# A change to a kernel

A Trainium2 kernel in raw Bass. Each change is traced through the code before it is run; then its result is given, and at the end why.

## The inputs

From the reference program:

~~~python
D_MODEL = 1024
BATCH = 1
SEQ = 256
DEPTH = 2
N_A_LAYERS = DEPTH // 2
N_B_LAYERS = DEPTH - N_A_LAYERS
N_META = 16
EPS = 1e-6
NEG_INF = -1e30
D_FF = 2816
GLA_HEADS = 4
GLA_DK = D_MODEL // 2 // GLA_HEADS
GLA_DV = D_MODEL // GLA_HEADS
GLA_QK = GLA_HEADS * GLA_DK
GLA_V = GLA_HEADS * GLA_DV
GLA_RANK = 16
GLA_TAU = 16.0
GLA_IN = 2 * GLA_QK + 2 * GLA_V + GLA_RANK
CHUNK = 64
N_Q_HEADS = 16
N_KV_HEADS = 4
HEAD_DIM = 64
GROUP = N_Q_HEADS // N_KV_HEADS
WINDOW = 128
ROT_DIM = HEAD_DIM // 4
ROPE_THETA = 500000.0
DEPTH_2 = 1
HG_HEADS = 4
HG_DK = 128
HG_DV = 128
HG_KEY_WIDTH = HG_HEADS * HG_DK
HG_WIDTH = HG_HEADS * HG_DV
HG_CHUNK = 64
MB_HEADS = 8
MB_DH = 64
MB_WIDTH = MB_HEADS * MB_DH
MB_BLOCK = 256
MB_TOPK = 3
MB_QCHUNK = 16
REL_BUCKETS = 32
REL_MAX_DIST = 128
N_GROUPS = 4
EXPERTS_PER_GROUP = 8
N_EXPERTS = N_GROUPS * EXPERTS_PER_GROUP
TOP_K = 2
EXPERT_HIDDEN = 512
MOE_BLOCK = 128
DN_ALPHA = (2.0 * DEPTH_2) ** 0.25
DN_BETA = (8.0 * DEPTH_2) ** -0.25
def setup_inputs(seed=0):
    out = dict(first_inputs(seed))
    for name, value in second_inputs(seed + 1).items():
        if name != "x":
            out[name + "_2"] = value
    return out
def setup_inputs(seed=0):
    import zlib
    import numpy as np
    out = dict(_drawn_inputs(seed))
    spreads = {}
    factors = {'gla_norm': 2.706,
     'kv_norm': 3.182,
     'swa_sinks': 8.0,
     'b_in_2': 8.0,
     'lb_logits_2': 7.995,
     'hg_norm_g_2': 3.565,
     'rel_bias_2': 3.22,
     'b_group_2': 38.335,
     'b_expert_2': 24.197,
     'ln2_b_2': 2.809}
    for name, (base, spread) in spreads.items():
        noise = np.random.default_rng([zlib.crc32(name.encode()), seed]).standard_normal(out[name].shape)
        drawn = base * np.exp(spread * noise) if base else spread * noise
        out[name] = __import__('jax').numpy.asarray(drawn.astype(out[name].dtype))
    for name, factor in factors.items():
        out[name] = (out[name] * factor).astype(out[name].dtype)
    return out
~~~

## The kernel

This version passes the check below. Parts that the changes do not touch are left out, as marked.

~~~python
from contextlib import ExitStack
import numpy as np
import concourse.bass as bass
from concourse import mybir
F32 = mybir.dt.float32
F32R = mybir.dt.float32r
I32 = mybir.dt.int32
U32 = mybir.dt.uint32
ALU = mybir.AluOpType
ACT = mybir.ActivationFunctionType
AX = mybir.AxisListType.X
P = 128
D = 1024
KT = D // P
SEQ = 256
META = 16
TA = SEQ + META
# ... lines 18 to 22 left out
RANK = 16
NEG = -1e30
ALPHA = float(2.0 ** 0.25)
NE, EH = 32, 512
# ... lines 27 to 32 stand in the diff
OUT_UNIT = FT * P
HALF = OUT_UNIT // 2
EXP_UNITS = 6
C_COLS = {}
for _name, _n in (("ident", P), ("ones", P), ("rot", P), ("pairmask", P), ("upper", P), ("iota", 2 * SLOTS),
                  ("reset_g", TA), ("reset_h", SEQ), ("cos", TA), ("sin", TA),
                  ("swa0", P + META), ("swa1", SEQ + META), ("ninf", SEQ), ("onehot", 384)):
    C_COLS[_name] = (sum(n for _, n in C_COLS.values()), _n)
NC_COLS = sum(n for _, n in C_COLS.values())
LEVELS = [64, 32, 16, 8, 4, 2, 1, 0]
P_COLS = {}
for _name, _n in (("gains", 96), ("kv_norm", KT), ("b_gate", GH), ("gla_norm", 2), ("w_lr", KT * RANK),
                  ("w_gate", GH * GDK), ("b_in", 44), ("lb_logits", 8), ("hg_norm", 4), ("ln1_g", KT), ("ln1_b", KT),
                  ("w_route", KT * 36), ("b_route", 36), ("rel_bias", 8), ("sinks", 32)):
    P_COLS[_name] = (sum(n for _, n in P_COLS.values()), _n)
NP_COLS = sum(n for _, n in P_COLS.values())
def constants():
    c = {k: np.zeros((P, n), np.float32) for k, (_, n) in C_COLS.items()}
# ... lines 51 to 91 left out
        first, self.n = self.n, self.n + n
# ... lines 93 to 95 left out
        self.banks, self.base = banks, {b: uses[b] for b in banks}
        for i in range(n):
            uses[banks[i % len(banks)]] += 1
    def at(self, i, it=0, body=0):
        b = self.banks[i % len(self.banks)]
        return b, self.base[b] + i // len(self.banks) + it * (body // len(self.banks))
def two_blocks(nc, xT, w_units, w_out_units, w_gate_up, w_down, table, levels, params, rows, out):
    ctx = ExitStack()
    with ctx:
# ... lines 105 to 119 left out
        small = sb("small", [P, 320])
        cst = sb("cst", [P, NC_COLS])
# ... lines 122 to 126 left out
        with before_moe as early:
# ... lines 128 to 135 left out
            arena = eb("arena", [P, ARENA])
# ... lines 137 to 142 left out
        def C(name, a=0, b=None, parts=slice(0, P)):
            at, n = C_COLS[name]
            return cst[parts, at + a:at + (n if b is None else b)]
        def W(name, a=0, b=None, parts=slice(0, P)):
            at, n = P_COLS[name]
            return par[parts, at + a:at + (n if b is None else b)]
# ... lines 149 to 151 left out
        place = [0]
        def room(n):
            at = place[0]
            place[0] += n
            assert place[0] <= ARENA, place[0]
            return arena[:, at:at + n]
        w_route = hw[:, 0:KT * 36]
# ... lines 159 to 164 stand in the diff
        s_krot = arena[:, 2 * FT * TA + 2 * TA:2 * FT * TA + 4 * TA]
        g_v = room(2 * D)
        g_vm = room(D)
        g_r = zg
        g_b = room(GH * TA)
        g_att = g_b
        g_sq = room(2 * GH * TA)
        g_e1, g_e2 = g_sq[:, 0:GH * TA], g_sq[:, GH * TA:2 * GH * TA]
        g_o = room(KT * TA)
        g_e0, g_k = g_o[:, 0:GH * TA], g_o[:, GH * TA:2 * GH * TA]
        g_kw, g_q = room(GH * TA), room(GH * TA)
        g_kwT = room(GH * 384)
        g_s = room(GH * 4 * GDV)
        g_dec = room(GH * 4)
        g_lr = room(TA)
        place[0] = 0
# ... lines 181 to 188 stand in the diff
        b_p = room(8 * SEQ)
        b_kf, b_q = b_p[:, 0:4 * SEQ], b_p[:, 4 * SEQ:8 * SEQ]
        b_b, b_e, b_qk = (room(4 * SEQ) for _ in range(3))
        b_bo, b_sq = b_b, b_qk
        b_v, b_mv = room(2 * 512), room(2 * 512)
        b_mq, b_mk = room(4 * SEQ), room(4 * SEQ)
        b_bias = room(8 * SEQ)
        b_att = room(3 * 512)
# ... lines 197 to 203 stand in the diff
            place[0] += n
            assert place[0] <= moe.shape[1], place[0]
            return moe[:, at:at + n]
# ... lines 207 to 210 left out
        for name, n in (("lg", 72), ("gl", 8), ("gt", 8), ("g1", 8), ("ge", 8), ("em", 64), ("tmp", 64), ("tmp2", 64), ("o1", 64),
                        ("o2", 64), ("gtop", 2), ("top1", 2), ("top2", 2), ("place", 2), ("ev", 2), ("pg", 2),
# ... lines 213 to 230 left out
        b_br = arena[:, 2 * FT * TA:2 * FT * TA + 8 * 384]
# ... lines 232 to 234 left out
        full = [sem(f"full{b}") for b in range(8)]
        evac = [sem(f"evac{b}") for b in range(8)]
# ... lines 237 to 250 left out
        q_roped, neg_max, exp_made, p_ready = (sem(n) for n in ("q_roped", "neg_max", "exp_made", "p_ready"))
# ... lines 252 to 264 left out
        MAIN = [0, 1, 2, 3]
# ... lines 266 to 270 left out
        def tiles(name, banks, n):
            plan[name] = Tiles(uses, banks, n)
        tiles("stat0", [7], 1)
        tiles("rconst", [6], 1)
        tiles("bias", [4, 5], 8)
        ffn_plan(0)
        tiles("stat1", [7], 1)
        tiles("stat2", [7], 1)
        tiles("lr", [4], 1)
        plan["r"] = (units.take(4), Tiles(uses, MAIN, 8))
        tiles("gate", [4, 5, 6, 7], 4)
        plan["v"] = (units.take(4), Tiles(uses, MAIN, 12))
        plan["k"] = (units.take(2), Tiles(uses, MAIN, 4))
        plan["q"] = (units.take(2), Tiles(uses, MAIN, 4))
        tiles("att", [0, 1, 2, 3], 4)
        tiles("kwT", [4, 5, 6, 7], 4)
        tiles("kv", list(range(8)), 12)
        tiles("o", list(range(8)), 8)
        tiles("gst", MAIN, 4)
        plan["gout"] = (units.take(4), Tiles(uses, MAIN, 8))
        tiles("stat3", [7], 1)
        tiles("stat4", [7], 1)
        ffn_plan(1)
        tiles("stat5", [7], 1)
        tiles("stat6", [7], 1)
        plan["ks"] = (units.take(1), Tiles(uses, MAIN, 2))
        tiles("krot", [4, 5], 2)
        plan["vs"] = (units.take(1), Tiles(uses, [2, 3, 0], 3))
        ffn_plan(2)
        tiles("stat7", [7], 1)
# ... lines 301 to 308 stand in the diff
        tiles("stat10", [7], 1)
        ffn_plan(3)
        tiles("stat11", [7], 1)
        SECTIONS = ["z", "hq", "ga", "gb", "hgate", "mq", "mk", "hi", "mv"]
        for name in SECTIONS:
            n_units = 4 if name in ("ga", "gb") else 2
            plan[name] = (units.take(n_units), Tiles(uses, MAIN, 2 * n_units))
        tiles("lvl", [4, 5, 6, 7], 16)
# ... lines 317 to 324 stand in the diff
        plan["wo"] = (units.take(4), Tiles(uses, [0, 1, 2], 8))
        tiles("route", [3], 1)
        tiles("xtok", [4, 5, 6, 7], 4)
        tiles("pos", [5], 1)
        tiles("cnt", [6], 1)
        N_UNITS = units.n
        tiles("e_gather", [4], 1)
        tiles("e_gather_2", [5], 1)
# ... lines 333 to 335 left out
        u, row, orow = 0, 0, 0
        for key, val in plan.items():
            if not isinstance(val, tuple):
                continue
            n = {"out": KT, "in": FT}.get(key.rstrip("0123"), None)
            first = val[0]
            nxt = min([v[0] for v in plan.values() if isinstance(v, tuple) and v[0] > first] + [N_UNITS])
            n = nxt - first
            if key.startswith("out"):
                runs.append((1, orow, first, n))
                orow += n
            elif runs and runs[-1][0] == 0 and runs[-1][2] + runs[-1][3] == first:
                runs[-1] = (0, runs[-1][1], runs[-1][2], runs[-1][3] + n)
                row += n
            else:
                runs.append((0, row, first, n))
                row += n
        is_out = [False] * N_UNITS
        for kind, _, first, n in runs:
# ... lines 355 to 363 left out
        def _(sp):
# ... lines 365 to 372 left out
            for kind, row, first, n in runs:
                head = RAW if first == 0 else 0
                for j in range(head):
                    load(kind, row + j, first + j)
                if head:
                    sp.dma_start(cst[:, :], table).then_inc(consts_in, 16)
                row, first, n = row + head, first + head, n - head
# ... lines 380 to 406 left out
        def _(pool):
# ... lines 408 to 421 left out
            for i in range(8):
                src = bias_rows[i, 127:127 + P * 383].rearrange("(p n) -> p n", p=P)[:, 0:SEQ]
                pool.dma_start(b_bias[:, i * SEQ:(i + 1) * SEQ], src).then_inc(bias_in, 16)
            pool.dma_start(b_lv, levels).then_inc(levels_in, 16)
            pool.dma_start(b_rows, rows[:, 0:1024]).then_inc(rows_in, 16)
# ... lines 427 to 430 left out
            pool.dma_start(m_g, rows[:, 1024:2048]).then_inc(ln2_in, 16)
            pool.dma_start(m_b, rows[:, 2048:3072]).then_inc(ln2_in, 16)
# ... lines 433 to 442 left out
        def _(pe):
            def mm(out_ap, lhsT, rhs, start, stop):
                return nc.tensor.matmul(out_ap, lhsT, rhs, start=start, stop=stop, skip_group_check=True)
            def turn(out_ap, in_ap):
                k = in_ap.shape[0]
                return nc.tensor.transpose(out_ap, in_ap, C("ident", 0, k, slice(0, k)))
            def free(t):
                if not isinstance(t[1], int) or t[1] > 0:
                    pe.wait_ge(evac[t[0]], t[1])
                return ps[t[0]]
            def taken(t):
                pe.wait_ge(evac[t[0]], t[1] + 1)
# ... lines 455 to 458 left out
            def three(out_ap, hi, lo, moving_hi, moving_lo, start, stop):
                first = mm(out_ap, hi, moving_hi, start, False)
                mm(out_ap, hi, moving_lo, False, False)
                return first, mm(out_ap, lo, moving_hi, False, stop)
            def project_as_made(u, T, i, src, w, x_base):
                ts = [T.at(i), T.at(i + 1)]
                cs = [arrive(u, j) for j in range(2)]
                banks = [free(t) for t in ts]
                for k in range(KT):
                    x = slice(k * TA, k * TA + w)
                    pe.wait_ge(x_ready, x_base + k + 1)
                    for j in range(2):
                        first, m = three(banks[j][:, 0:w], part(w_hi, cs[j], k * P, P), part(w_lo, cs[j], k * P, P),
                                         src[0][:, x], src[1][:, x], k == 0, k == KT - 1)
                        if (k, j) in ((0, 0), (KT - 1, 1)):
                            first.then_inc(half_begun, 1)
                        if k == KT - 1:
                            m.then_inc(full[ts[j][0]], 1)
            def project(u, T, i, src, w, it=0, body=0, kt=KT, n_tiles=2, at=0, x_base=None, between=None):
# ... lines 478 to 480 left out
                for j in range(n_tiles):
# ... lines 482 to 485 left out
                    for k in range(kt):
# ... lines 487 to 490 left out
                        first, m = three(bank[:, 0:w], part(w_hi, c, a, P), part(w_lo, c, a, P),
                                         src[0][:, x], src[1][:, x], k == 0, k == kt - 1)
                        if j % (n_tiles // 2) == 0 and k == 0:
                            first.then_inc(half_begun, 1)
# ... lines 495 to 497 left out
            def project_tokens(u, T, i, src, spans, between=None):
                for j, (a, n) in enumerate(spans):
                    t = T.at(i + j)
                    bank = free(t)
                    for k in range(KT):
# ... lines 503 to 505 left out
                        first, m = three(bank[0:n, 0:256], src[0][:, x], src[1][:, x],
                                         part(w_hi, c, k % 4 * 256, 256), part(w_lo, c, k % 4 * 256, 256),
                                         k == 0, k == KT - 1)
                        if (j, k) in ((0, 0), (len(spans) - 1, 4)):
                            first.then_inc(half_begun, 1)
# ... lines 511 to 518 left out
            def stat_end(n, w):
                t = plan[f"stat{n}"].at(0)
                pe.wait_ge(sq_made, 8 * (n // 2 + 1))
                mm(ps[t[0]][:, 0:w], C("ones"), sq[:, 1, 0:w], False, True).then_inc(full[t[0]], 1)
# ... lines 523 to 536 left out
            X, HID = (x_hi, x_lo), (hid_hi, hid_lo)
            def ffn(n, x_base, w, between=None):
# ... lines 539 to 545 left out
                for j in range(KT):
# ... lines 547 to 550 left out
                    for k in range(FT):
# ... lines 552 to 559 left out
                        first, m = three(bank[:, 0:w], part(w_hi, c, a, P), part(w_lo, c, a, P),
                                         hid_hi[:, x], hid_lo[:, x], k == 0, k == FT - 1)
                        if k % (FT // 2) == 0:
                            first.then_inc(half_begun, 1)
                    m.then_inc(full[t[0]], 1)
                stat_end(2 * G_INDEX[n] + 1, w)
            def first_stat():
# ... lines 567 to 569 left out
                for i in range(8):
                    t = plan["bias"].at(i)
                    bank = free(t)
                    mm(bank[:, 0:384], W("rel_bias", i, i + 1, slice(0, 32)).to_broadcast([32, P]),
                       C("onehot", 0, 384, slice(0, 32)), True, True).then_inc(full[t[0]], 1)
# ... lines 575 to 615 left out
            for i in range(GH):
# ... lines 617 to 620 left out
                turn(bank[0:META, 256:384], g_kw[:, i * TA + SEQ:(i + 1) * TA]).then_inc(full[t[0]], 1)
            for i in range(GH):
                taken(plan["kwT"].at(i))
                T = plan["kv"]
# ... lines 625 to 648 left out
            for i in range(GH):
                taken(plan["o"].at(2 * i + 1))
                t = plan["gst"].at(i)
                bank = free(t)
                mm(bank[:, 0:TA], C("ones"), tile(g_sq, 2 * i, TA), True, False)
                mm(bank[:, 0:TA], C("ones"), tile(g_sq, 2 * i + 1, TA), False, True).then_inc(full[t[0]], 1)
            u0, T = plan["gout"]
            for j in range(4):
                project(u0 + j, T, 2 * j, X, TA, x_base=None if j else 16,
                        between=(lambda: stat_begin(3, TA)) if j == 3 else None)
# ... lines 659 to 663 left out
            project_tokens(u0, T, 0, HID, ((0, P), (P, P), (SEQ, META)), lambda: stat(6, TA, True))
            for i in range(2):
                taken(plan["ks"][1].at(i))
                t = plan["krot"].at(i)
                bank = free(t)
                mm(bank[:, 0:TA], C("rot"), tile(s_kraw, i, TA), True, True).then_inc(full[t[0]], 1)
            ffn(2, 40, SEQ)
            u0, T = plan["sq"]
            def rotate(j):
                for i in (2 * j, 2 * j + 1):
                    taken(plan["sq"][1].at(i))
                    t = plan["qrot"].at(i)
                    bank = free(t)
                    mm(bank[:, 0:SEQ], C("rot"), s_q[:, i * SEQ:(i + 1) * SEQ], True, True).then_inc(full[t[0]], 1)
            for j in range(4):
                project(u0 + j, T, 2 * j, X, SEQ, x_base=None if j else 48,
                        between=(lambda: stat(8, SEQ)) if j == 1 else None)
# ... lines 681 to 735 stand in the diff
                        between=(lambda: stat_begin(9, SEQ)) if j == 3 else None)
            stat_end(9, SEQ)
            ffn(3, 64, SEQ, lambda: stat(10, SEQ))
            def level(n):
                if n == 0:
                    taken(plan["hq"][1].at(3))
                if LEVELS[n]:
                    pe.wait_ge(lvl_ready, n + 1)
                for p in range(2):
                    t = plan["lvl"].at(2 * n + p)
                    bank = free(t)
# ... lines 747 to 771 left out
            bank = free(t)
# ... lines 773 to 779 left out
            taken(plan["cross"].at(0))
            taken(plan["hi"][1].at(3))
            for i in range(4):
                t = plan["ho"].at(i)
                bank = free(t)
                v0, v1 = b_v[:, i * P:(i + 1) * P], b_v[:, 512 + i * P:512 + (i + 1) * P]
                mm(bank[:, 0:P], v0, b_att[:, i * P:(i + 1) * P], True, False)
                mm(bank[:, P:SEQ], v1, b_att[:, 512 + i * P:512 + (i + 1) * P], False, False)
                mm(bank[:, P:SEQ], v0, b_att[:, 1024 + i * P:1024 + (i + 1) * P], False, True).then_inc(full[t[0]], 1)
            for i in range(4):
                taken(plan["ho"].at(i))
# ... lines 791 to 806 stand in the diff
                    project(u0 + j, T, 4 * j, X, SEQ, kt=4, n_tiles=4, at=at, x_base=None if j else 80 + at)
            u0, T = plan["wo"]
            t_route = plan["route"].at(0)
            def tokens(m):
                taken(T.at(m))
                x_tiles = [plan["xtok"].at(2 * p + m // 4) for p in range(2)]
                if m == 0:
                    free(t_route)
                for p in range(2):
                    if m % 4 == 0:
                        free(x_tiles[p])
                    xs = h[:, m * TA + p * P:m * TA + (p + 1) * P]
                    x = turn(ps[x_tiles[p][0]][:, m % 4 * P:(m % 4 + 1) * P], xs)
# ... lines 820 to 830 left out
            for j in range(4):
                project(u0 + j, T, 2 * j, X, SEQ, x_base=None if j else 88,
                        between=(lambda: tokens_2(2)) if j == 3 else None)
# ... lines 834 to 850 left out
            mm(bank[:, 32:64], C("ones"), M0, False, True).then_inc(full[t[0]], 1)
# ... lines 852 to 854 left out
            mm(bank[:, 0:32], C("ones"), M1, False, True).then_inc(full[t[0]], 1)
# ... lines 856 to 862 left out
            def combine():
                for p in range(2):
                    for n in range(2):
                        hs = slice(64 * n, 64 * n + 64)
# ... lines 867 to 919 left out
            for half, name in enumerate(("e_gather", "e_gather_2")):
                t = plan[name].at(0)
                gather(free(t), half).then_inc(full[t[0]], 1)
# ... lines 923 to 932 left out
        def _(act):
            chain, ahead = [0], [0]
            def did(ins):
                ins.then_inc(act_chain, 1)
                chain[0] += 1
            def own():
                act.wait_ge(act_chain, chain[0])
            def filled(t):
                act.wait_ge(full[t[0]], t[1] + 1)
                return ps[t[0]]
            def split_half(u, j, it=0, filled_since=False):
# ... lines 944 to 948 left out
                nc.scalar.activation(part(w_hi, c, 0, n), raw_slot(u, j * n, n), ACT.Copy).then_inc(hi_made, 1)
# ... lines 950 to 960 left out
            def high(m, src, w, dst=x_hi, **scale):
                nc.scalar.activation(tile(dst, m, w), src, ACT.Copy, **scale).then_inc(xhi_made, 1)
# ... lines 963 to 1052 left out
            nc.scalar.activation(g_e2, g_e1, ACT.Ln, bias=C("ones", 0, 1)).then_inc(soft_made, 1)
# ... lines 1054 to 1065 left out
            for i in range(8):
# ... lines 1067 to 1069 left out
                nc.scalar.activation(tile(g_o, i, TA), bank[:, 0:TA], ACT.Copy, scale=W("gla_norm", i % 2, i % 2 + 1))\
# ... lines 1071 to 1087 left out
            for i, n in enumerate((P, P, META)):
                t = plan["vs"][1].at(i)
                nc.scalar.activation(vs[0:n, i, :], filled(t)[0:n, 0:256], ACT.Copy, scale=small[0:n, 256 + i:257 + i])\
                    .then_inc(evac[t[0]], 1)
            split_to(plan["in2"][0] + 1)
            ffn(2, 7, SEQ)
            operands(8, SEQ, lambda m: gain(8, m))
# ... lines 1095 to 1134 stand in the diff
            root_stat(10, SEQ)
            ffn(3, 11, SEQ)
            for m in range(KT):
# ... lines 1138 to 1170 left out
            for i in range(4):
                t = plan["ho"].at(i)
                bank = filled(t)
                nc.scalar.activation(b_sq[:, i * SEQ:(i + 1) * SEQ], bank[:, 0:SEQ], ACT.Square)
# ... lines 1175 to 1181 stand in the diff
            nc.scalar.activation(small[:, LN_STD], small[:, LN_MV + 1:LN_MV + 4:2], ACT.Sqrt, bias=small[:, 265:266])\
                .then_inc(ln_std, 1)
            act.wait_ge(x_scale, 1)
# ... lines 1185 to 1197 left out
            for half, name in enumerate(("e_gather", "e_gather_2")):
                t = plan[name].at(0)
                nc.scalar.activation(m_xT[:, half * 512:(half + 1) * 512], filled(t)[:, :], ACT.Copy)\
                    .then_inc(evac[t[0]], 1)
            with act.Fori(0, n_pairs) as pair:
                for s in range(2):
# ... lines 1204 to 1208 left out
                    if s == 1:
                        act.wait_ge(full[4], E_BASE[4] + b)
                        nc.scalar.activation(m_xT[:, 0:512], ps[4][:, :], ACT.Copy).then_inc(evac[4], 1)
                    act.wait_ge(full[6], E_BASE[6] + b + 1)
                    nc.scalar.activation(m_hT, ps[6][:, 0:256], ACT.Copy).then_inc(ht_made, 1)
                    nc.scalar.activation(m_pT, ps[6][:, 256:512], ACT.Copy).then_inc(evac[6], 1)
                    if s == 1:
                        act.wait_ge(full[4], E_BASE[4] + b + 1)
                        nc.scalar.activation(m_xT[:, 512:1024], ps[4][:, :], ACT.Copy).then_inc(evac[4], 1)
# ... lines 1218 to 1228 left out
        def _(dve):
            chain, ahead, stds, highs, sums, turns = [0], [0], [0], [0], [0], [0]
            v = nc.vector
            def did(ins):
                ins.then_inc(dve_chain, 1)
                chain[0] += 1
                return chain[0]
            def own(c=None):
                dve.wait_ge(dve_chain, chain[0] if c is None else c)
            def then(ins):
                did(ins)
                own()
            def filled(t):
                dve.wait_ge(full[t[0]], t[1] + 1)
                return ps[t[0]]
# ... lines 1244 to 1340 left out
            def ffn_in(n, w):
                u0, T = plan[f"in{n}"]
                def hidden(j, it):
                    tg, tu = T.at(2 * j, it, 4), T.at(2 * j + 1, it, 4)
                    at = it * (2 * TA) + j * TA
                    cols = slice(at, at + w) if isinstance(it, int) else bass.ds(at, w)
# ... lines 1347 to 1356 left out
                    low_part((hid_hi[:, cols], hid_lo[:, cols]), x).then_inc(hid_made, 1)
# ... lines 1358 to 1461 left out
            for i in range(GH):
# ... lines 1463 to 1467 left out
                v.tensor_tensor(g_att[0:META, i * TA + SEQ:(i + 1) * TA], bank[0:META, SEQ:TA],
                                C("pairmask", 0, META, slice(0, META)), ALU.mult).then_inc(evac[t[0]], 1)
# ... lines 1470 to 1520 left out
            for i in range(2):
                t = plan["krot"].at(i)
                bank = filled(t)
                v.tensor_tensor(tile(s_krot, i, TA), bank[:, 0:TA], C("sin"), ALU.mult).then_inc(evac[t[0]], 1)
                mine(t)
                mine(plan["ks"][1].at(i))
                then(v.tensor_tensor(kT[:, i, :], tile(s_kraw, i, TA), C("cos"), ALU.mult))
# ... lines 1528 to 1534 left out
            def rotate(i):
# ... lines 1536 to 1540 left out
                did(v.tensor_tensor(q, q, C("cos", 0, SEQ), ALU.mult))
                v.tensor_tensor(x, bank[:, 0:SEQ], C("sin", 0, SEQ), ALU.mult).then_inc(evac[t[0]], 1)
                own()
                mine(t)
                v.tensor_tensor(q, q, x, ALU.add).then_inc(q_roped, 1)
            for j in range(4):
# ... lines 1547 to 1551 left out
                if j == 1:
                    turn_back(SEQ)
                if j:
                    rotate(2 * j - 2)
# ... lines 1556 to 1575 stand in the diff
                        then(v.tensor_scalar(small[:, at:at + 4], small[:, at:at + 4], -1.0, None, ALU.mult))
                        v.tensor_tensor(small[:, at + 4:at + 8], small[:, at:at + 4], sk, ALU.add).then_inc(neg_max, 1)
# ... lines 1578 to 1599 stand in the diff
            residual("sout", 9, SEQ, lambda m: gain(10, m))
            sum_squares(SEQ)
            split_to(plan["in3"][0] + 1)
            inverse_rms(10, SEQ)
            ffn_in(3, SEQ)
            residual("out3", 11, SEQ, per=1)
            did(v.tensor_tensor(w_route.rearrange("p (k n) -> p k n", k=KT), W("w_route").rearrange("p (k n) -> p k n", k=KT),
                                W("ln1_g").rearrange("p (k a) -> p k a", a=1).to_broadcast([P, KT, 36]), ALU.mult))
            dve.wait_ge(bias_in, 8 * 16)
            for i in range(8):
                last = v.tensor_tensor(b_bias[:, i * SEQ:(i + 1) * SEQ], b_bias[:, i * SEQ:(i + 1) * SEQ], C("ninf"), ALU.add)
            did(last)
            did(v.memset(b_att[:, 0:1024], 0.0))
            for i in range(4):
# ... lines 1614 to 1618 left out
                did(v.tensor_scalar(k, k, small[:, 244 + i:245 + i], None, ALU.mult))
# ... lines 1620 to 1624 left out
            for i in range(4):
                did(v.tensor_tensor_scan(b_b[:, i * SEQ:(i + 1) * SEQ], C("reset_h"), b_e[:, i * SEQ:(i + 1) * SEQ],
# ... lines 1627 to 1629 left out
            def merge(n):
                for p in range(2):
                    t = plan["lvl"].at(2 * n + p)
                    bank = filled(t)
                    mask = b_lv[:, n * P:(n + 1) * P].bitcast(U32).rearrange("p (a s) -> p a s", a=1).to_broadcast([P, 4, P])
                    v.copy_predicated(b_att[:, p * 512:(p + 1) * 512].rearrange("p (a s) -> p a s", a=4), mask,
                                      bank[:, :].rearrange("p (a s) -> p a s", a=4)).then_inc(evac[t[0]], 1)
            for n in range(8):
# ... lines 1638 to 1656 left out
                did(v.tensor_tensor(w3[:, :, 0, :], k3[:, :, 0, :], d3[:, :, 0, :], ALU.mult))
# ... lines 1658 to 1666 left out
            v.tensor_copy(b_att[:, 1024:1536], filled(t)[:, :]).then_inc(evac[t[0]], 1)
# ... lines 1668 to 1679 left out
            def finish_head(i):
# ... lines 1681 to 1683 left out
                then(v.reciprocal(r, r))
                mine(plan["hgate"][1].at(i))
                o = b_a[:, i * SEQ:(i + 1) * SEQ]
# ... lines 1687 to 1696 stand in the diff
            for i in range(KT):
                split_to(plan["pa"][0] + i // 4 + 1)
                t = plan["pa"][1].at(i)
                v.tensor_tensor(tile(zg, i, SEQ), filled(t)[:, 0:SEQ], tile(b_sga, i, SEQ), ALU.mult)\
                    .then_inc(evac[t[0]], 1)
            for i in range(KT):
                split_to(plan["pb"][0] + i // 4 + 1)
                t = plan["pb"][1].at(i)
# ... lines 1705 to 1707 left out
                did(v.tensor_tensor(tile(zg, i, SEQ), tile(zg, i, SEQ), gate, ALU.add))
# ... lines 1709 to 1719 left out
            did(v.memset(m_zero, 0.0))
            did(v.tensor_scalar(m_pT, cst[:, 0:2 * P], 0.0, None, ALU.mult))
            did(v.tensor_scalar(m_y[0], cst[:, 0:512], 0.0, None, ALU.mult))
            v.tensor_scalar(m_y[1], cst[:, 0:512], 0.0, None, ALU.mult).then_inc(y_ready, 1)
# ... lines 1724 to 1756 left out
                then(v.tensor_reduce(r_["place"], two(tmp), AX, ALU.min))
                then(v.tensor_tensor(two(one), two(tmp), spread(r_["place"], n), ALU.is_equal))
# ... lines 1759 to 1833 left out
            then(v.tensor_reduce(r_["place"][0:1, 0:1], pairs, AX, ALU.add))
            v.tensor_copy(meta_i[0:1, MAXB:MAXB + 1], r_["place"][0:1, 0:1]).then_inc(table_ready, 1)
# ... lines 1836 to 1903 left out
def kernel(x, meta_tokens, norm_gains, w_ffn_in, w_ffn_out, gla_w_in, gla_w_gate, gla_b_gate, gla_norm, gla_w_out,
# ... lines 1905 to 1941 left out
    def cols(vec):
# ... lines 1943 to 1964 left out
    rows = np.ascontiguousarray(np.broadcast_to(
# ... lines 1966 to 1975 left out
~~~

## The check

Each version is built for the chip and then run in the instruction-level simulator with its race detector on. The run must end, and the outputs must be finite and agree with the reference within bounds. A version can fail by a data race, a semaphore race, a deadlock, NaN or inf, wrong values, a read of memory that it has not written, or a refusal by the build. The simulator fills memory that was never written with NaN and refuses most reads of bytes that still belong to an earlier tile. The race detector takes semaphore waits and drains, with what follows from them, as order. Queue order serves between TensorE's matmuls and transposes, except in the row-tile case below; on another engine it does not order a compute instruction's write after an earlier compute instruction's read, whatever the distance. It also counts as data races, when nothing orders them, two engines on one PSUM bank and 32-partition quadrant, reads included; two matmuls from different row tiles of one tiling mode into one bank and quadrant; and two Pool instructions in which different Q7 cores both read or both write the same 16 partitions, the cores being counted from each operand's start partition. A wait on an engine's compute instruction covers its earlier compute instructions. Most reads of SBUF or PSUM bytes last written under another tensor's name are refused, padding included.

## Change 1, to the kernel above

~~~diff
--- before.py
+++ after.py
@@ -27,6 +27,8 @@
 ARENA = 19008
 SLOTS = 64
 MAXB = NE + 2 * SEQ // SLOTS
+SWA_ROW = P + SEQ + 2 * META
+MOBA_ROW = P + SEQ
 RAW = 2
 PARTS = 4
 UNIT = 2 * KT * P
@@ -159,6 +161,17 @@
         R_SUM, R_BIAS, LN_STATS, LN_MV = slice(110, 146), slice(146, 182), 184, 208
         LN_RS, LN_STD, LN_NEG, LN_SHIFT = slice(212, 214), slice(214, 216), slice(216, 218), slice(218, 220)
         m_lg, m_lb = zg[:, 0:D], zg[:, D:2 * D]
+        SWA_SEGS = (((0, P, 0), (P, META, SEQ)), ((0, P, 0), (P, P, P), (2 * P, META, SEQ)))
+        MOBA_SEGS = (((0, P, 0),), ((0, P, 0), (P, P, P)))
+        SWA_TURNS = ((512, ((0, 0), (1, 256))), (384, ((2, 0),)), (384, ((3, 0),)))
+        MOBA_TURNS = ((256, ((0, 0), (1, P))), (512, ((2, 0), (3, 256))))
+        def turned_at(turns):
+            at, base = {}, 0
+            for n, parts in turns:
+                for u, c in parts:
+                    at[u] = base + c
+                base += n
+            return at
         def tile(buf, m, t, w=TA):
             return buf[:, m * w:m * w + t]
         s_kraw = arena[:, 2 * FT * TA:2 * FT * TA + 2 * TA]
@@ -181,8 +194,8 @@
         s_q = room(KT * SEQ)
         s_t = room(2 * SEQ)
         s_o = room(KT * SEQ)
-        a_p = room(2 * 4 * TA)
-        a_pT = room(2 * 4 * 384)
+        a_p = [room(2 * SWA_ROW) for _ in range(3)]
+        a_pT = [room(1280) for _ in range(2)]
         place[0] = 0
         b_sga, b_sgb = zg, room(KT * SEQ)
         b_sg = room(4 * SEQ)
@@ -197,7 +210,8 @@
         b_a = room(4 * SEQ)
         b_lv = room(len(LEVELS) * P)
         b_rows = room(2 * 512)
-        b_pT = arena[:, place[0] - 2 * 1024:place[0] - 2 * 1024 + 4 * 384]
+        b_pT = [arena[:, place[0] - 2 * 1024 + i * 768:place[0] - 2 * 1024 + (i + 1) * 768] for i in range(2)]
+        b_ps = [b_p[:, 0:2 * MOBA_ROW], b_p[:, 2 * MOBA_ROW:4 * MOBA_ROW], b_att[:, 0:2 * MOBA_ROW]]
         place[0] = 0
         def moe_room(n):
             at = place[0]
@@ -301,8 +315,8 @@
         tiles("stat8", [7], 1)
         plan["sq"] = (units.take(4), Tiles(uses, MAIN, 8))
         tiles("qrot", [4, 5], 8)
-        tiles("ss", MAIN, 32)
-        tiles("sT", [4, 5, 6], 32)
+        tiles("ss", MAIN, 16)
+        tiles("sT", [4, 5, 6], 24)
         tiles("sv", [7], 8)
         plan["sout"] = (units.take(4), Tiles(uses, MAIN, 8))
         tiles("stat9", [7], 1)
@@ -317,8 +331,8 @@
         tiles("cross", [4], 1)
         tiles("ho", [0, 1, 2, 3], 4)
         tiles("hst", [4, 5, 6, 7], 4)
-        tiles("bs", MAIN, 16)
-        tiles("bT", [4, 5, 6], 16)
+        tiles("bs", MAIN, 8)
+        tiles("bT", [4, 5, 6], 8)
         tiles("bv", [7], 4)
         plan["pa"] = (units.take(2), Tiles(uses, MAIN, 8))
         plan["pb"] = (units.take(2), Tiles(uses, MAIN, 8))
@@ -681,55 +695,57 @@
                 if j:
                     rotate(j - 1)
             rotate(3)
-            def attend(names, groups, first, pb, pitch, pT, q_of, k_of, v_of, segs, done, lag=0):
+            def attend(names, groups, first, pbs, pTs, second, row, q_of, k_of, v_of, segs, turns, done):
                 S, TT, V = (plan[x] for x in names)
+                t_at = turned_at(turns)
                 def scores(g):
                     done(g)
-                    for u in range(4):
-                        n, b = divmod(u, 2)
-                        t = S.at(4 * g + u)
+                    ts = [S.at(2 * g + b) for b in range(2)]
+                    banks = [free(t) for t in ts]
+                    for n in range(2):
+                        for at, size, key in segs[n]:
+                            for b in range(2):
+                                hs = slice(64 * b, 64 * b + 64)
+                                c = n * second + at
+                                m = mm(banks[b][:, c:c + size], q_of(g, hs, n), k_of(g, hs, key, size), True, True)
+                                if n and at == segs[n][-1][0]:
+                                    m.then_inc(full[ts[b][0]], 1)
+                def turns_of(g):
+                    for i, (cols, parts) in enumerate(turns):
+                        t = TT.at(len(turns) * g + i)
                         bank = free(t)
-                        hs = slice(64 * b, 64 * b + 64)
-                        for at, size, key in segs(n):
-                            m = mm(bank[:, at:at + size], q_of(g, hs, n), k_of(g, hs, key, size), True, True)
+                        for u, c in parts:
+                            n, b = divmod(u, 2)
+                            pe.wait_ge(p_ready, first + 4 * g + u + 1)
+                            for s, (at, size, key) in enumerate(segs[n]):
+                                a = b * row + n * second + at
+                                m = turn(bank[0:size, c + s * P:c + (s + 1) * P], pbs[g % 3][:, a:a + size])
                         m.then_inc(full[t[0]], 1)
                 def outputs(g):
                     t = V.at(g)
                     bank = free(t)
-                    for u in range(4):
-                        n, b = divmod(u, 2)
-                        taken(TT.at(4 * g + u))
-                        ss = segs(n)
-                        for s, (at, size, key) in enumerate(ss):
-                            a = (g % (1 + lag) * 4 + u) * 384 + s * P
-                            m = mm(bank[64 * b:64 * b + 64, n * P:(n + 1) * P], v_of(g, b, key, size),
-                                   pT[0:size, a:a + P], s == 0, s == len(ss) - 1)
+                    taken(TT.at(len(turns) * (g + 1) - 1))
+                    for n in range(2):
+                        for s, (at, size, key) in enumerate(segs[n]):
+                            for b in range(2):
+                                a = t_at[2 * n + b] + s * P
+                                m = mm(bank[64 * b:64 * b + 64, n * P:(n + 1) * P], v_of(g, b, key, size),
+                                       pTs[g % 2][0:size, a:a + P], s == 0, s == len(segs[n]) - 1)
                     m.then_inc(full[t[0]], 1)
                 scores(0)
+                scores(1)
                 for g in range(groups):
-                    if g + 1 < groups:
-                        scores(g + 1)
-                    for u in range(4):
-                        n, b = divmod(u, 2)
-                        t = TT.at(4 * g + u)
-                        bank = free(t)
-                        pe.wait_ge(p_ready, first + 4 * g + u + 1)
-                        for s, (at, size, key) in enumerate(segs(n)):
-                            a = ((g % 2) * 4 + u) * pitch + at
-                            p = pb[:, a:a + size]
-                            m = turn(bank[0:size, s * P:(s + 1) * P], p)
-                        m.then_inc(full[t[0]], 1)
-                    if g >= lag:
-                        outputs(g - lag)
-                if lag:
-                    outputs(groups - 1)
-            swa_segs = (((0, P, 0), (P, META, SEQ)), ((0, P, 0), (P, P, P), (SEQ, META, SEQ)))
-            attend(("ss", "sT", "sv"), 8, 0, a_p, TA, a_pT,
+                    if g + 2 < groups:
+                        scores(g + 2)
+                    turns_of(g)
+                    if g:
+                        outputs(g - 1)
+                outputs(groups - 1)
+            attend(("ss", "sT", "sv"), 8, 0, a_p, a_pT, P + META, SWA_ROW,
                    lambda g, hs, n: s_q[hs, g * SEQ + n * P:g * SEQ + (n + 1) * P],
                    lambda g, hs, key, size: kT[hs, g // 4, key:key + size],
                    lambda g, b, key, size: vs[0:size, key // P, (2 * (g // 4) + b) * 64:(2 * (g // 4) + b) * 64 + 64],
-                   lambda n: swa_segs[n],
-                   lambda g: pe.wait_ge(q_roped, g + 1), lag=1)
+                   SWA_SEGS, SWA_TURNS, lambda g: pe.wait_ge(q_roped, g + 1))
             u0, T = plan["sout"]
             for j in range(4):
                 project(u0 + j, T, 2 * j, X, SEQ, x_base=None if j else 56,
@@ -791,16 +807,15 @@
                 t = plan["hst"].at(i)
                 bank = free(t)
                 mm(bank[:, 0:SEQ], C("ones"), b_sq[:, i * SEQ:(i + 1) * SEQ], True, True).then_inc(full[t[0]], 1)
-            moba_segs = (((0, P, 0),), ((0, P, 0), (P, P, P)))
             def moba_ready(g):
                 if g == 0:
                     taken(plan["mk"][1].at(3))
                     taken(plan["mv"][1].at(3))
-            attend(("bs", "bT", "bv"), 4, 32, b_p, SEQ, b_pT,
+            attend(("bs", "bT", "bv"), 4, 32, b_ps, b_pT, P, MOBA_ROW,
                    lambda g, hs, n: b_mq[hs, g * SEQ + n * P:g * SEQ + (n + 1) * P],
                    lambda g, hs, key, size: b_mk[hs, g * SEQ + key:g * SEQ + key + size],
                    lambda g, b, key, size: b_mv[0:size, key // P * 512 + (2 * g + b) * 64:key // P * 512 + (2 * g + b) * 64 + 64],
-                   lambda n: moba_segs[n], moba_ready)
+                   MOBA_SEGS, MOBA_TURNS, moba_ready)
             for name, at in (("pa", 0), ("pb", 4)):
                 u0, T = plan[name]
                 for j in range(2):
@@ -1095,40 +1110,39 @@
             split_to(plan["sq"][0] + 1)
             root_stat(8, SEQ)
             split_to(plan["sq"][0] + 4)
-            def attend(names, groups, first, pb, pitch, pT, widths, n_full, meta, o, sinks, lag=0):
+            def attend(names, groups, first, pbs, pTs, second, row, turns, o, sinks):
                 S, TT, V = (plan[x] for x in names)
-                def outputs(g):
-                    t = V.at(g)
-                    nc.scalar.activation(o[:, g * SEQ:(g + 1) * SEQ], filled(t)[:, 0:SEQ], ACT.Copy).then_inc(evac[t[0]], 1)
-                for g in range(groups):
-                    at = 16 + (g % 2) * 16
+                def exponents(g):
+                    at = 16 + (g % 3) * 16
                     act.wait_ge(neg_max, first + g + 1)
                     if sinks:
                         nc.scalar.activation(small[:, at + 4:at + 8], small[:, at + 4:at + 8], ACT.Exp)
                     for u in range(4):
-                        a = ((g % 2) * 4 + u) * pitch
-                        p = pb[:, a:a + widths[u // 2]]
+                        n, b = divmod(u, 2)
+                        a = b * row + n * second
+                        p = pbs[g % 3][:, a:a + (row - second if n else second)]
                         e = nc.scalar.activation(p, p, ACT.Exp, bias=small[:, at + u:at + u + 1],
                                                  accum_out=small[:, at + 8 + u:at + 9 + u])
-                        if u == 3:
-                            e.then_inc(exp_made, 1)
-                    for u in range(4):
-                        t = TT.at(4 * g + u)
-                        bank = filled(t)
-                        if g > lag:
-                            act.wait_ge(full[V.at(g - 1 - lag)[0]], V.at(g - 1 - lag)[1] + 1)
-                        n = n_full[u // 2] * P
-                        a = (g % (1 + lag) * 4 + u) * 384
-                        c = nc.scalar.activation(pT[:, a:a + n], bank[:, 0:n], ACT.Copy)
-                        if meta:
-                            c = nc.scalar.activation(pT[0:META, a + n:a + n + P], bank[0:META, n:n + P], ACT.Copy)
-                        c.then_inc(evac[t[0]], 1)
-                    if g >= lag:
-                        outputs(g - lag)
-                if lag:
-                    outputs(groups - 1)
-            attend(("ss", "sT", "sv"), 8, 0, a_p, TA, a_pT, (P + META, SEQ + META), (1, 2), True, s_o, True,
-                   lag=1)
+                    e.then_inc(exp_made, 1)
+                def outputs(g):
+                    t = V.at(g)
+                    nc.scalar.activation(o[:, g * SEQ:(g + 1) * SEQ], filled(t)[:, 0:SEQ], ACT.Copy).then_inc(evac[t[0]], 1)
+                exponents(0)
+                for g in range(groups):
+                    if g + 1 < groups:
+                        exponents(g + 1)
+                    if g >= 2:
+                        act.wait_ge(full[V.at(g - 2)[0]], V.at(g - 2)[1] + 1)
+                    base = 0
+                    for i, (cols, parts) in enumerate(turns):
+                        t = TT.at(len(turns) * g + i)
+                        nc.scalar.activation(pTs[g % 2][:, base:base + cols], filled(t)[:, 0:cols], ACT.Copy)\
+                            .then_inc(evac[t[0]], 1)
+                        base += cols
+                    if g:
+                        outputs(g - 1)
+                outputs(groups - 1)
+            attend(("ss", "sT", "sv"), 8, 0, a_p, a_pT, P + META, SWA_ROW, SWA_TURNS, s_o, True)
             branch_out("sout", 9, 9, par, SEQ)
             operands(10, SEQ, lambda m: gain(10, m))
             split_to(plan["in3"][0] + 1)
@@ -1175,7 +1189,7 @@
                 nc.scalar.activation(b_a[:, i * SEQ:(i + 1) * SEQ], bank[:, 0:SEQ], ACT.Copy).then_inc(evac[t[0]], 1)
             for i in range(4):
                 root(plan["hst"].at(i), b_e[:, i * SEQ:(i + 1) * SEQ], b_e[:, i * SEQ:(i + 1) * SEQ])
-            attend(("bs", "bT", "bv"), 4, 8, b_p, SEQ, b_pT, (P, SEQ), (1, 2), False, b_bo, False)
+            attend(("bs", "bT", "bv"), 4, 8, b_ps, b_pT, P, MOBA_ROW, MOBA_TURNS, b_bo, False)
             split_to(N_UNITS)
             nc.scalar.preload_act_table(ACT.Sqrt)
             act.wait_ge(stats_made, 1)
@@ -1556,20 +1570,22 @@
                     rotate(2 * j - 1)
             rotate(6)
             rotate(7)
-            def attend(names, groups, first, pb, pitch, widths, mask_of, sinks, between=None):
+            def attend(names, groups, first, pbs, second, row, masks_of, sinks, between=None):
                 S = plan[names[0]]
                 def maxima(g):
-                    at = 16 + (g % 2) * 16
-                    for u in range(4):
-                        w = widths[u // 2]
-                        t = S.at(4 * g + u)
-                        p = pb[:, ((g % 2) * 4 + u) * pitch:((g % 2) * 4 + u) * pitch + w]
-                        v.scalar_tensor_tensor(p, filled(t)[:, 0:w], 0.125, mask_of(g, u), ALU.mult, ALU.add)\
-                            .then_inc(evac[t[0]], 1)
+                    at = 16 + (g % 3) * 16
+                    pb = pbs[g % 3]
+                    for b in range(2):
+                        t = S.at(2 * g + b)
+                        bank = filled(t)
+                        for c, w, mask in masks_of(g, b):
+                            e = v.scalar_tensor_tensor(pb[:, b * row + c:b * row + c + w], bank[:, c:c + w], 0.125, mask,
+                                                       ALU.mult, ALU.add)
+                        e.then_inc(evac[t[0]], 1)
                     mine(t)
-                    p4 = pb[:, (g % 2) * 4 * pitch:(g % 2 + 1) * 4 * pitch].rearrange("p (u t) -> p u t", u=4)
-                    did(v.tensor_reduce(small[:, at:at + 2], p4[:, 0:2, 0:widths[0]], AX, ALU.max))
-                    then(v.tensor_reduce(small[:, at + 2:at + 4], p4[:, 2:4, 0:widths[1]], AX, ALU.max))
+                    p3 = pb.rearrange("p (b t) -> p b t", b=2)
+                    did(v.tensor_reduce(small[:, at:at + 2], p3[:, :, 0:second], AX, ALU.max))
+                    then(v.tensor_reduce(small[:, at + 2:at + 4], p3[:, :, second:row], AX, ALU.max))
                     if sinks:
                         sk = W("sinks", 4 * g, 4 * g + 4)
                         then(v.tensor_tensor(small[:, at:at + 4], small[:, at:at + 4], sk, ALU.max))
@@ -1578,22 +1594,30 @@
                     else:
                         v.tensor_scalar(small[:, at:at + 4], small[:, at:at + 4], -1.0, None, ALU.mult)\
                             .then_inc(neg_max, 1)
-                maxima(0)
-                for g in range(groups):
-                    if g + 1 < groups:
-                        maxima(g + 1)
-                    at = 16 + (g % 2) * 16
+                def normalise(g):
+                    at = 16 + (g % 3) * 16
                     dve.wait_ge(exp_made, first + g + 1)
                     if sinks:
                         then(v.tensor_tensor(small[:, at + 8:at + 12], small[:, at + 8:at + 12],
                                              small[:, at + 4:at + 8], ALU.add))
                     then(v.reciprocal(small[:, at + 12:at + 16], small[:, at + 8:at + 12]))
                     for u in range(4):
-                        p = pb[:, ((g % 2) * 4 + u) * pitch:((g % 2) * 4 + u) * pitch + widths[u // 2]]
+                        n, b = divmod(u, 2)
+                        a = b * row + n * second
+                        p = pbs[g % 3][:, a:a + (row - second if n else second)]
                         v.tensor_scalar(p, p, small[:, at + 12 + u:at + 13 + u], None, ALU.mult).then_inc(p_ready, 1)
+                maxima(0)
+                maxima(1)
+                normalise(0)
+                for g in range(groups):
+                    if g + 2 < groups:
+                        maxima(g + 2)
+                    if g + 1 < groups:
+                        normalise(g + 1)
                     if between is not None:
                         between(g)
-            attend(("ss",), 8, 0, a_p, TA, (P + META, SEQ + META), lambda g, u: C("swa0") if u < 2 else C("swa1"), True)
+            at = C_COLS["swa0"][0]
+            attend(("ss",), 8, 0, a_p, P + META, SWA_ROW, lambda g, b: ((0, SWA_ROW, cst[:, at:at + SWA_ROW]),), True)
             for m in range(KT):
                 mine(plan["sv"].at(m))
                 to_x(m, s_o[:, m * SEQ:(m + 1) * SEQ], SEQ)
@@ -1687,10 +1711,10 @@
                 then(v.scalar_tensor_tensor(o, o, W("hg_norm", i, i + 1), r, ALU.mult, ALU.mult))
                 then(v.tensor_tensor(o, o, b_sg[:, i * SEQ:(i + 1) * SEQ], ALU.mult))
                 to_x(i, o, SEQ)
-            def moba_bias(g, u):
-                head = 2 * g + u % 2
-                return b_bias[:, head * SEQ + P:(head + 1) * SEQ] if u < 2 else b_bias[:, head * SEQ:(head + 1) * SEQ]
-            attend(("bs",), 4, 8, b_p, SEQ, (P, SEQ), moba_bias, False, finish_head)
+            def moba_bias(g, b):
+                at = (2 * g + b) * SEQ
+                return (0, P, b_bias[:, at + P:at + SEQ]), (P, SEQ, b_bias[:, at:at + SEQ])
+            attend(("bs",), 4, 8, b_ps, P, MOBA_ROW, moba_bias, False, finish_head)
             for m in range(4):
                 mine(plan["bv"].at(m))
                 to_x(4 + m, b_bo[:, m * SEQ:(m + 1) * SEQ], SEQ)
~~~

### Trace

1. The hunks in order.
- Constants: `SWA_ROW` = 128+256+32 = 416, `MOBA_ROW` = 384.
- Tables: `SWA_SEGS`, `MOBA_SEGS`, the turn tables and `turned_at`.
- Arena: `a_p` becomes 3×832 columns, `a_pT` 2×1280.
- MoBA arena: `b_pT` becomes two 768-column halves; `b_ps` takes two pieces of `b_p` and one of `b_att`.
- Plan: `ss` 32→16, `sT` 32→24, `bs` 16→8, `bT` 16→8 tiles.
- PE `attend`: scores run two groups ahead, turns pack several heads per bank, outputs lag by one.
- ACT `attend`: exponents run one group ahead; one full-height copy per turn tile.
- DVE `attend`: three slots in `small` and P; merged masks.

2. Space. SWA: 2496+2560 = 5056 columns, against 2176+3072 = 5248 before, so it shrinks. `b_pT` starts 2048 columns before the end of the MoBA arena and covers 1536, the old extent. `b_ps` uses 1536 of the 2048 columns of `b_p` and 768 of the 1536 of `b_att`. All fits.

3. Score layout. For n=0 the SWA columns are 0:128 and 128:144; for n=1, with `second` = 144, they are 144:272, 272:400 and 400:416, under 512. `cst[:, at:at + SWA_ROW]` spans swa0 (144) then swa1 (272), adjacent in `C_COLS`, so the mask matches. MoBA puts 128 at 0 and 256 at 128, with the same bias slices as before. Do the two heads' row tiles meet in a bank? `S.at(2 * g + b)` gives g=0 banks 0,1; g=1 banks 2,3; g=2 banks 0,1. Rows 0:64 and 64:128 always go to different banks. `full` rises once per tile, at the last segment of n=1. Closed.

4. Deadlock, SWA. PE: S0 S1 S2 T0 S3 T1 O0 S4 T2 O1, ending T7 O6 O7. DVE: M0 M1 N0 M2 N1 M3 N2, ending M7 N6 N7. ACT: E0 E1 copy0 E2 copy1 out0 E3, wait O0, copy2 out1. S2 needs M0's evacuation of banks 0,1; T0 needs N0, which needs E0, which needs M0. S3 needs M1; N1 needs E1; copy1 needs T1; out0 needs O0, which PE reaches after T1. T2 needs copy1. O1 needs out0, which ACT issues right after copy1. At the end, E7 precedes copy6 and N7 precedes T7. No cycle. `p_ready` reaches 32, then MoBA starts at `first`=32; `neg_max` and `exp_made` continue at 8.

5. Slot reuse. May M3 write `pbs[0]` while T0 still reads it? M3 waits for `full` of S3, which PE issues after T0, and the check lets a wait on an engine's compute instruction cover its earlier compute instructions. N0 waited for E0, and M3 follows N0, so the `small` slot is also ordered; E3 waits for `neg_max` of M3. Columns 48:64 of `small` are newly used; each is written before its read, and any other owner lies in lines left out.

6. `pTs[g % 2]`. At g=2, ACT waits `full[V.at(0)]` before rewriting half 0, which O0 read. PE's `taken(TT.at(len(turns) * (g + 1) - 1))` waits for the last copy, and that covers ACT's earlier ones. For MoBA, tiles 0,1 are banks 4,5, tiles 2,3 are banks 6,4; the same wait serves. Closed.

7. `b_att` as the third MoBA slot. The `ho` matmuls read it on PE. M2 waits for S2 of MoBA, which PE issues later, so the write is ordered. `finish_head` touches `b_a`, `b_e`, `b_sg`, none of these.

8. Output matmuls. Heads b=0 and b=1 are interleaved with `s == 0` starts in partitions 0:64 and 64:128 of bank 7. The Trainium skill's PSUM page confines the clearing to the written 32-partition quadrants, so neither head clears the other's bits. n=1's start comes after n=0's groups have ended. Sums stay right.

9. SWA turns and copy. `turn(bank[0:size, c + s * P:c + (s + 1) * P], ...)` with size 16 writes only partitions 0:16 for the meta segment. Tile 0 of every group is bank 4: meta at 128:256 and 384:512. Tiles 1 and 2 are banks 5 and 6, meta at 256:384. The removed copy read `bank[:, 0:n]` and then only `bank[0:META, n:n + P]`. The new one is `filled(t)[:, 0:cols]`, all 128 partitions over 512 or 384 columns.

10. Who wrote partitions 16:128 there before? Bank 5, 0:384: the `bias` matmuls write `bank[:, 0:384]` on banks 4 and 5, so bank 5 closes. Bank 4, 384:512: `bias` stops at 384; `krot` stops at 272 and `qrot` at 256. `lvl`, `xtok` and `e_gather` come later. Bank 6, 272:384: the printed `kwT` write to 256:384 has only META rows. Several bodies (`kv`, `rconst`, `gate`, `lr`, `o`, the FFN plan) are left out. Of these `kv` visits bank 4 once (tile 4) and bank 6 once (tile 6); whether it fills 512 columns cannot be seen.

11. Does the surplus reach a result? `pTs[g % 2][0:size, a:a + P]` takes 16 rows for meta, so stale or NaN rows 16:128 are never multiplied. Values in the output stay right. The fault is the read itself: at group 0, ACT reads bank 4 partitions 16:128, columns 384:512, with no printed writer.

12. MoBA has no such gap: its segments are all 128 wide, so each 256- or 512-column tile is fully written.

13. Weighing. Queue order, semaphores, spaces and arithmetic close. The remaining exposure is the widened copy of bank 4 (and bank 6), which on the printed lines reads PSUM bytes no instruction has filled, and would do so on every schedule at the first SWA group. Only an unseen wide `kv` tile or other initial write would cover it. The forecast is a refusal for reading unwritten memory, held with moderate confidence.

Verdict before the run: it reads memory that it has not written, or goes out of bounds (chance of passing: 40 in 100).

### Result

The version read memory that it had not written, or went out of bounds.

~~~text
RuntimeError: Attempt to read data for psum tensor ps4 (id: 5) accessed memory that's partially uninitialized
~~~

## Trying a fix

Step 11 found it: `ps4` is bank 4, where the turns of SWA tile 0 fill only partitions 0:16 of columns 128:256 and 384:512. The full-height `filled(t)[:, 0:cols]` copy reads the rest too; meta blocks need a separate `META`-row copy.

~~~diff
--- before.py
+++ after.py
@@ -1137,6 +1137,12 @@
                     for i, (cols, parts) in enumerate(turns):
                         t = TT.at(len(turns) * g + i)
-                        nc.scalar.activation(pTs[g % 2][:, base:base + cols], filled(t)[:, 0:cols], ACT.Copy)\
-                            .then_inc(evac[t[0]], 1)
+                        pitch = cols // len(parts)
+                        n = pitch - P if sinks else pitch
+                        src = filled(t)[:, 0:cols].rearrange("p (u t) -> p u t", u=len(parts))
+                        dst = pTs[g % 2][:, base:base + cols].rearrange("p (u t) -> p u t", u=len(parts))
+                        c = nc.scalar.activation(dst[:, :, 0:n], src[:, :, 0:n], ACT.Copy)
+                        if sinks:
+                            c = nc.scalar.activation(dst[0:META, :, n:pitch], src[0:META, :, n:pitch], ACT.Copy)
+                        c.then_inc(evac[t[0]], 1)
                         base += cols
                     if g:
~~~

Each SWA tile is read only where its turns wrote: full blocks at 128 partitions, meta blocks at 16. `sinks` is true for SWA alone, so MoBA keeps one copy per tile. `evac` still rises once, on the last copy, which covers the first. The outputs read the same rows and columns. The small risks are the three-dimensional operands and a later fault, such as a race over the reused slots, that the first message hid. Chance of passing: 85 in 100.

The patched version passed the check.

The run confirms that reading META blocks at 16 partitions removes the refusal, and no fault hidden behind it showed; the patched version was not run on a chip. The patch cures the read of unfilled rows and adds no wait. It gives up the one copy per SWA tile: each now takes two, while MoBA keeps one. The same loop also narrows the copies of tiles 1 and 2, in banks 5 and 6. By step 10 the `bias` matmuls had already filled what the copy reads in bank 5, and no run tested bank 6 alone.

## Why change 1 failed

The rule that decides the case comes from the check: a read of PSUM bytes that nothing has written is refused, even where no result uses them. Before the change, ACT took the META rows with a separate copy, `bank[0:META, n:n + P]`, which kept each read to rows that the transposes had filled. On a chip the surplus rows would likely be harmless, since the output matmul takes `pTs[g % 2][0:size, a:a + P]`.

The trace in hindsight. No step needs correcting for this result. Steps 9 and 10 decided it: step 9 set 16-row transposes against a 128-partition copy, and step 10 recounted the earlier writers of bank 4 and found none printed for columns 384:512. Step 11 rightly held that the surplus rows reach no result.

Step 10 had to leave open what the left-out bodies of `kv`, `o`, `gate` and others write; the message settles that they did not cover all that the copy reads in bank 4. The doubt about bank 6, columns 272:384, was not tested, because the run stopped at `ps4`; the patched version reads the META blocks there by 16 rows only.

To carry over. When a change merges PSUM evacuations into one copy over a packed tile, check for each packed segment how many partitions its writer fills, and for the rest which earlier instruction wrote those columns of that bank.
